# Layout and initialisation of the forget-gate decay operands (`sel`, `fneg`) used by the FoX attention score matmuls

A Trainium2 kernel in raw Bass, reviewed for correctness before it was run.

## The reference

~~~python
import jax, jax.numpy as jnp
from jax import lax
import numpy as np
D_MODEL = 1024
BATCH = 1
SEQ = 512
DEPTH = 1
CHUNK = 64
Q_BLOCK = 128
GLA_HEADS = 4
GLA_DK = 128
GLA_DV = 256
GLA_RANK = 16
GLA_TAU = 16.0
GLA_QK = GLA_HEADS * GLA_DK
GLA_V = GLA_HEADS * GLA_DV
FOX_HEADS = 8
FOX_HD = 128
FOX_W = FOX_HEADS * FOX_HD
N_EXPERTS = 32
TOP_K = 4
D_FF = 1024
SWIGLU_LIMIT = 7.0
SWIGLU_ALPHA = 1.702
MOE_BLOCK = 128
LN_EPS = 1e-5
DEEPNORM_ALPHA = (2 * DEPTH) ** 0.25
DEEPNORM_BETA = (8 * DEPTH) ** -0.25
IN_SPLITS = (GLA_QK, GLA_QK, GLA_V, GLA_RANK, GLA_V, FOX_W, FOX_W, FOX_W, FOX_HEADS, D_MODEL, D_MODEL)
IN_COLS = sum(IN_SPLITS)
kernel_name = "gla_fox_gated_hybrid_moe_deepnorm"
def split_cols(t, sizes):
    idx, acc = [], 0
    for s in sizes[:-1]:
        acc += s
        idx.append(acc)
    return jnp.split(t, idx, axis=-1)
def layer_norm(x, g, b):
    xf = x.astype(jnp.float32)
    mu = jnp.mean(xf, axis=-1, keepdims=True)
    var = jnp.mean(jnp.square(xf - mu), axis=-1, keepdims=True)
    y = (xf - mu) * lax.rsqrt(var + LN_EPS) * g.astype(jnp.float32) + b.astype(jnp.float32)
    return y.astype(x.dtype)
def gla_branch(q, k, v, gate_low, r, w_gate_up, b_gate, g_norm):
    B, S, _ = q.shape
    n = S // CHUNK
    f32 = jnp.float32
    log_a = jax.nn.log_sigmoid((gate_low @ w_gate_up + b_gate).astype(f32)) / GLA_TAU
    qh = q.astype(f32).reshape(B, n, CHUNK, GLA_HEADS, GLA_DK) * (GLA_DK ** -0.5)
    kh = k.astype(f32).reshape(B, n, CHUNK, GLA_HEADS, GLA_DK)
    vh = v.astype(f32).reshape(B, n, CHUNK, GLA_HEADS, GLA_DV)
    la = log_a.reshape(B, n, CHUNK, GLA_HEADS, GLA_DK)
    cum = jnp.cumsum(la, axis=2)
    total = cum[:, :, -1]
    k_dec = kh * jnp.exp(total[:, :, None] - cum)
    d_state = jnp.einsum('bnchk,bnchv->bnhkv', k_dec, vh)
    def step(state, inp):
        dec, ds = inp
        new = jnp.exp(dec)[..., None] * state + ds
        return new, new
    s0 = jnp.zeros((B, GLA_HEADS, GLA_DK, GLA_DV), f32)
    _, states = lax.scan(step, s0, (jnp.moveaxis(total, 1, 0), jnp.moveaxis(d_state, 1, 0)))
    states = jnp.moveaxis(states, 0, 1)
    o = jnp.einsum('bnchk,bnhkv->bnchv', qh, states)
    o = o * lax.rsqrt(jnp.mean(jnp.square(o), axis=-1, keepdims=True) + LN_EPS) * g_norm.astype(f32)
    o = o.reshape(B, S, GLA_V) * jax.nn.silu(r.astype(f32))
    return o.astype(q.dtype)
def fox_branch(q, k, v, f_logit):
    B, S, _ = q.shape
    f32 = jnp.float32
    qh = q.reshape(B, S, FOX_HEADS, FOX_HD).transpose(0, 2, 1, 3)
    kh = k.reshape(B, S, FOX_HEADS, FOX_HD).transpose(0, 2, 1, 3)
    vh = v.reshape(B, S, FOX_HEADS, FOX_HD).transpose(0, 2, 1, 3)
    cum_f = jnp.cumsum(jax.nn.log_sigmoid(f_logit.astype(f32)), axis=1).transpose(0, 2, 1)
    scale = FOX_HD ** -0.5
    outs = []
    for i in range(S // Q_BLOCK):
        lo, hi = i * Q_BLOCK, (i + 1) * Q_BLOCK
        s = jnp.einsum('bhqd,bhkd->bhqk', qh[:, :, lo:hi], kh[:, :, :hi]).astype(f32) * scale
        s = s + cum_f[:, :, lo:hi, None] - cum_f[:, :, None, :hi]
        causal = (lo + jnp.arange(Q_BLOCK))[:, None] >= jnp.arange(hi)[None, :]
        p = jax.nn.softmax(jnp.where(causal, s, -jnp.inf), axis=-1)
        outs.append(jnp.einsum('bhqk,bhkd->bhqd', p.astype(vh.dtype), vh[:, :, :hi]))
    o = jnp.concatenate(outs, axis=2)
    return o.transpose(0, 2, 1, 3).reshape(B, S, FOX_W)
def moe_ffn(h, w_router, b_router, w_gate_up, b_gate_up, w_down, b_down):
    B, S, D = h.shape
    T = B * S
    xt = h.reshape(T, D)
    logits = (xt @ w_router + b_router).astype(jnp.float32)
    top_val, top_idx = lax.top_k(logits, TOP_K)
    gates = jax.nn.softmax(top_val, axis=-1)
    A = T * TOP_K
    flat_e = top_idx.reshape(A)
    flat_tok = jnp.repeat(jnp.arange(T, dtype=jnp.int32), TOP_K)
    flat_g = gates.reshape(A)
    order = jnp.argsort(flat_e)
    se = flat_e[order]
    counts = jnp.bincount(flat_e, length=N_EXPERTS)
    starts = jnp.cumsum(counts) - counts
    padded = (counts + MOE_BLOCK - 1) // MOE_BLOCK * MOE_BLOCK
    pad_ends = jnp.cumsum(padded)
    pad_starts = pad_ends - padded
    dest = pad_starts[se] + jnp.arange(A, dtype=jnp.int32) - starts[se]
    n_blocks = (A + N_EXPERTS * (MOE_BLOCK - 1) + MOE_BLOCK - 1) // MOE_BLOCK
    P = n_blocks * MOE_BLOCK
    slot_tok = jnp.zeros((P,), jnp.int32).at[dest].set(flat_tok[order])
    slot_g = jnp.zeros((P,), jnp.float32).at[dest].set(flat_g[order])
    blk_start = jnp.arange(n_blocks, dtype=jnp.int32) * MOE_BLOCK
    blk_e = jnp.minimum(jnp.sum(blk_start[:, None] >= pad_ends[None, :], axis=1), N_EXPERTS - 1)
    xs = xt[slot_tok].reshape(n_blocks, MOE_BLOCK, D)
    def expert_block(args):
        xb, e = args
        gu = xb @ w_gate_up[e] + b_gate_up[e]
        gate = jnp.minimum(gu[:, :D_FF], SWIGLU_LIMIT)
        up = jnp.clip(gu[:, D_FF:], -SWIGLU_LIMIT, SWIGLU_LIMIT)
        glu = gate * jax.nn.sigmoid(SWIGLU_ALPHA * gate)
        return ((up + 1.0) * glu) @ w_down[e] + b_down[e]
    ys = lax.map(expert_block, (xs, blk_e)).reshape(P, D)
    ys = ys * slot_g[:, None].astype(ys.dtype)
    out = jax.ops.segment_sum(ys, slot_tok, num_segments=T)
    return out.reshape(B, S, D)
def setup_inputs(seed: int = 0) -> dict:
    key = jax.random.key(seed)
    ks = jax.random.split(key, 24)
    L, D, E = DEPTH, D_MODEL, N_EXPERTS
    nrm = lambda k, shape: jax.random.normal(k, shape, jnp.float32)
    col_scale = np.ones((IN_COLS,), np.float32)
    off = 2 * GLA_QK
    col_scale[off:off + GLA_V] = DEEPNORM_BETA
    off = 2 * GLA_QK + GLA_V + GLA_RANK + GLA_V + 2 * FOX_W
    col_scale[off:off + FOX_W] = DEEPNORM_BETA
    w_in = nrm(ks[1], (L, D, IN_COLS)) * (D ** -0.5) * jnp.asarray(col_scale)
    return {
        "x": nrm(ks[0], (BATCH, SEQ, D)),
        "ln_in_g": 1.0 + 0.02 * nrm(ks[2], (D,)),
        "ln_in_b": 0.02 * nrm(ks[3], (D,)),
        "w_in": w_in,
        "w_gla_gate_up": nrm(ks[4], (L, GLA_RANK, GLA_QK)) * (GLA_RANK ** -0.5),
        "b_gla_gate": 1.0 + 0.5 * nrm(ks[5], (L, GLA_QK)),
        "g_gla_norm": 1.0 + 0.02 * nrm(ks[6], (L, GLA_DV)),
        "b_forget": 4.0 + 0.5 * nrm(ks[7], (L, FOX_HEADS)),
        "w_gla_proj": nrm(ks[8], (L, GLA_V, D)) * (GLA_V ** -0.5) * DEEPNORM_BETA,
        "w_fox_proj": nrm(ks[9], (L, FOX_W, D)) * (FOX_W ** -0.5) * DEEPNORM_BETA,
        "w_out": nrm(ks[10], (L, D, D)) * (D ** -0.5) * DEEPNORM_BETA,
        "ln_mix_g": 1.0 + 0.02 * nrm(ks[11], (L, D)),
        "ln_mix_b": 0.02 * nrm(ks[12], (L, D)),
        "w_router": nrm(ks[13], (L, D, E)) * (D ** -0.5),
        "b_router": 0.01 * nrm(ks[14], (L, E)),
        "w_gate_up": nrm(ks[15], (L, E, D, 2 * D_FF)) * (D ** -0.5) * DEEPNORM_BETA,
        "b_gate_up": 0.02 * nrm(ks[16], (L, E, 2 * D_FF)),
        "w_down": nrm(ks[17], (L, E, D_FF, D)) * (D_FF ** -0.5) * DEEPNORM_BETA,
        "b_down": 0.02 * nrm(ks[18], (L, E, D)),
        "ln_ffn_g": 1.0 + 0.02 * nrm(ks[19], (L, D)),
        "ln_ffn_b": 0.02 * nrm(ks[20], (L, D)),
    }
def reference(x, ln_in_g, ln_in_b, w_in, w_gla_gate_up, b_gla_gate, g_gla_norm, b_forget,
              w_gla_proj, w_fox_proj, w_out, ln_mix_g, ln_mix_b, w_router, b_router,
              w_gate_up, b_gate_up, w_down, b_down, ln_ffn_g, ln_ffn_b):
    h = layer_norm(x, ln_in_g, ln_in_b)
    for l in range(DEPTH):
        proj = h @ w_in[l]
        (gq, gk, gv, g_low, g_r, fq, fk, fv, f_f, z_gla, z_fox) = split_cols(proj, IN_SPLITS)
        y_gla = gla_branch(gq, gk, gv, g_low, g_r, w_gla_gate_up[l], b_gla_gate[l], g_gla_norm[l]) @ w_gla_proj[l]
        y_fox = fox_branch(fq, fk, fv, f_f + b_forget[l]) @ w_fox_proj[l]
        mixed = jax.nn.sigmoid(z_gla) * y_gla + jax.nn.sigmoid(z_fox) * y_fox
        h = layer_norm(DEEPNORM_ALPHA * h + mixed @ w_out[l], ln_mix_g[l], ln_mix_b[l])
        ffn = moe_ffn(h, w_router[l], b_router[l], w_gate_up[l], b_gate_up[l], w_down[l], b_down[l])
        h = layer_norm(DEEPNORM_ALPHA * h + ffn, ln_ffn_g[l], ln_ffn_b[l])
    return h
_drawn_inputs = setup_inputs
def setup_inputs(seed=0):
    import zlib
    import numpy as np
    out = dict(_drawn_inputs(seed))
    spreads = {}
    factors = {'w_gla_gate_up': 4.491,
     'g_gla_norm': 29.232,
     'b_forget': 57.112,
     'b_router': 6.92,
     'b_gate_up': 8.0,
     'b_down': 6.319,
     'ln_ffn_g': 8.042,
     'ln_ffn_b': 8.362,
     'w_fox_proj': 3.687}
    for name, (base, spread) in spreads.items():
        noise = np.random.default_rng([zlib.crc32(name.encode()), seed]).standard_normal(out[name].shape)
        drawn = base * np.exp(spread * noise) if base else spread * noise
        out[name] = __import__('jax').numpy.asarray(drawn.astype(out[name].dtype))
    for name, factor in factors.items():
        out[name] = (out[name] * factor).astype(out[name].dtype)
    return out
~~~

## The kernel before

This version passed the check below.

Parts that the change does not touch are left out, as marked.

~~~python
import numpy as np
import concourse.bass as bass
from concourse import mybir
ALU = mybir.AluOpType
ACT = mybir.ActivationFunctionType
F32 = mybir.dt.float32
F32R = mybir.dt.float32r
BF16 = mybir.dt.bfloat16
I32 = mybir.dt.int32
U32 = mybir.dt.uint32
AX_X = mybir.AxisListType.X
P = 128
D = 1024
T = 512
TT = T // P
KT = D // P
CHUNK = 64
NCH = T // CHUNK
GH, GDK, GDV = 4, 128, 256
RANK = 16
TAU = 16.0
FH, FHD = 8, 128
E = 32
TOPK = 4
FF = 1024
LIMIT, SLOPE = 7.0, 1.702
EPS = 1e-5
ALPHA = 2.0 ** 0.25
BIG = 4096.0
OVMAX = 16
C_GQ, C_GK, C_GV = 0, GH * GDK, 2 * GH * GDK
C_LOW = C_GV + GH * GDV
C_R = C_LOW + RANK
C_FQ = C_R + GH * GDV
C_FK = C_FQ + FH * FHD
C_FV = C_FK + FH * FHD
C_FF = C_FV + FH * FHD
C_ZG = C_FF + FH
C_ZF = C_ZG + D
CW = 256
CE = KT * CW
RAW, SPL = 4, 3
XRAW, XSPL = 6, 4
DENSE = [("gk", j, "w_in", C_GK + CW * j) for j in range(2)]
DENSE += [("gv", j, "w_in", C_GV + CW * j) for j in range(4)]
DENSE += [("gq", j, "w_in", C_GQ + CW * j) for j in range(2)]
DENSE += [("gr", j, "w_in", C_R + CW * j) for j in range(4)]
DENSE += [("fv", j, "w_in", C_FV + CW * j) for j in range(4)]
for _j in range(4):
    DENSE += [("fq", _j, "w_in", C_FQ + CW * _j), ("fk", _j, "w_in", C_FK + CW * _j)]
DENSE += [("zg", j, "w_in", C_ZG + CW * j) for j in range(4)]
DENSE += [("zf", j, "w_in", C_ZF + CW * j) for j in range(4)]
NPROJ = len(DENSE)
DENSE += [("gp", j, "w_gla_proj", CW * j) for j in range(4)]
DENSE += [("fp", j, "w_fox_proj", CW * j) for j in range(4)]
NCD = len(DENSE)
DENSE += [("wo", _j, "w_out", CW * _j) for _j in range(4)]
ND = len(DENSE)
BY_TOKEN = ("gk", "gv", "fv")
GLA0 = 16
FSLOT = 30
ATT0 = 36
ATT_SLOTS = 16
GRS0 = 56
GUC, DNC = KT, 4
STEPC = GUC + DNC
NMAIN = E * STEPC
BODY_USES = STEPC // XRAW
PER_SLOT = ND // RAW
DVE_BODY_LINKS = 5
DVE_OV_LINKS = 1
class Steps:
    def __init__(self, engine, sem, start):
        self.engine, self.sem, self.start, self.used = engine, sem, start, 0
    def link(self, instruction):
        self.used += 1
        instruction.then_inc(self.sem, 1)
        self.engine.wait_ge(self.sem, self.start + self.used)
    def mark(self, instruction):
        self.used += 1
        instruction.then_inc(self.sem, 1)
    def join(self):
        self.engine.wait_ge(self.sem, self.start + self.used)
def build(nc, a, out):
    base = -(-nc.sbuf_base // 128) * 128
    def at(name, kb, shape, dtype=F32):
        return nc.alloc_sbuf_tensor_at(name, shape, dtype, offset=base + int(kb * 1024))
    raw = at("raw", 0, [P, RAW, CE])
    whi = at("whi", 32, [P, SPL, CE], F32R)
    wlo = at("wlo", 56, [P, SPL, CE], F32R)
    hT_hi = at("hT_hi", 80, [P, KT, T], F32R)
    hT_lo = at("hT_lo", 96, [P, KT, T], F32R)
    xt = at("xt", 112, [P, TT, D])
    lnin_g = at("lnin_g", 128, [P, D])
    lnin_b = at("lnin_b", 132, [P, D])
    gv = at("gv", 112, [P, TT, GH * GDV])
    gk = at("gk", 128, [P, TT, GH * GDK])
    gq = at("gq", 136, [P, GH, T])
    fqk = [at(f"fqk{b}", 112 + 8 * b, [P, 2, 2, T]) for b in range(2)]
    probs = at("probs", 128, [P, 2, T])
    probsT = at("probsT", 132, [P, 2, T])
    fneg = at("fneg", 136, [64, T], F32R)
    mix = at("mix", 112, [P, KT, T])
    szf = at("szf", 128, [P, KT, T])
    mix_hi = at("mix_hi", 96, [P, KT, T], F32R)
    mix_lo = at("mix_lo", 112, [P, KT, T], F32R)
    raw_lo = at("raw_lo", 0, [P, RAW, CE], F32R)
    gr = at("gr", 144, [P, KT, T])
    gr_hi = at("gr_hi", 160, [P, KT, T], F32R)
    gr_lo = at("gr_lo", 144, [P, KT, T], F32R)
    fv = at("fv", 160, [P, FH, TT, FHD])
    foxT = at("foxT", 176, [P, FH, T])
    foxT_lo = at("foxT_lo", 176, [P, FH, T], F32R)
    la = at("la", 160, [P, TT, GH * GDK])
    gtmp = at("gtmp", 168, [P, 2, T])
    smT = at("smT", 172, [33, T])
    w_up = at("w_up", 174, [33, T])
    state = at("state", 176, [P, NCH, GDV])
    osq = at("osq", 184, [P, 2, T])
    orstd = at("orstd", 188, [P, T])
    otmp = at("otmp", 190, [P, T])
    ftmp = at("ftmp", 188, [64, T], F32R)
    bias_raw = at("bias_raw", 176, [P, 768])
    bias_hi = at("bias_hi", 179, [P, 768], F32R)
    bias_lo = at("bias_lo", 182, [P, 768], F32R)
    h2 = at("h2", 80, [P, TT, D])
    lnmix_g = at("lnmix_g", 160, [P, D])
    lnmix_b = at("lnmix_b", 164, [P, D])
    h2T = at("h2T", 128, [P, KT, T])
    posm = at("posm", 104, [P, TT, E + 2])
    vals = at("vals", 105, [P, TT, E + 2, 4], F32R)
    gval = at("gval", 126, [P, TT, E])
    logits = at("logits", 112, [P, TT, E])
    top_v = at("top_v", 113, [P, TT, 8])
    top_i = at("top_i", 113.25, [P, TT, 8], U32)
    top_f = at("top_f", 113.5, [P, TT, 8])
    gate_e = at("gate_e", 113.75, [P, TT, TOPK])
    gate_s = at("gate_s", 114, [P, TT])
    gate_r = at("gate_r", 114.25, [P, TT])
    gates = at("gates", 114.5, [P, TT, TOPK])
    hot = at("hot", 115, [P, 3, TT, E, TOPK])
    member3 = at("member3", 121, [P, TT, 3 * E])
    posb = at("posb", 122.5, [P, TT, E])
    ovflag = at("ovflag", 123, [3 * E, 1])
    ovpre = at("ovpre", 123.25, [3 * E, 1])
    ovhot = at("ovhot", 123.5, [3 * E, OVMAX])
    ovtab = at("ovtab", 108, [1, 2 * OVMAX + 1], I32)
    lnffn_g = at("lnffn_g", 120, [P, D])
    lnffn_b = at("lnffn_b", 172, [P, D])
    raw2 = at("raw2", 128, [P, XRAW - RAW, CE])
    whi2 = at("whi2", 96, [P, CE], F32R)
    wlo2 = at("wlo2", 112, [P, CE], F32R)
    slots = at("slots", 124, [P, TT, P], F32R)
    xg = at("xg", 144, [P, D])
    xT_hi = at("xT_hi", 148, [P, KT, P], F32R)
    xT_lo = at("xT_lo", 152, [P, KT, P], F32R)
    gate_t = at("gate_t", 156, [P, FF])
    up_t = at("up_t", 160, [P, FF])
    act_t = at("act_t", 164, [P, FF])
    aT_hi = at("aT_hi", 168, [P, KT, P], F32R)
    y_t = at("y_t", 176, [P, D])
    bgu = at("bgu", 180, [P, 512], F32R)
    bdn = at("bdn", 182, [P, 512], F32R)
    aT_lo = at("aT_lo", 184, [P, KT, P], F32R)
    acc = at("acc", 80, [P, TT, D])
    ident = at("ident", 192, [P, P])
    suffix = at("suffix", 192.5, [P, P])
    incl = at("incl", 193, [P, P])
    strict = at("strict", 193.5, [P, P])
    ones = at("ones", 194, [P, P])
    ones_dv = at("ones_dv", 194.5, [P, P])
    negmask = at("negmask", 195, [P, P], BF16)
    ident_b = at("ident_b", 195.25, [P, P], BF16)
    iota = at("iota", 195.5, [P, T])
    w_rt = at("w_rt", 197.5, [P, KT, E])
    sm_raw = at("sm_raw", 198.5, [P, KT, RANK + FH])
    sm_hi = at("sm_hi", 199.25, [P, KT, RANK + FH], F32R)
    sm_lo = at("sm_lo", 200, [P, KT, RANK + FH], F32R)
    ones_r = at("ones_r", 200.75, [P, P], F32R)
    b_rt = at("b_rt", 201.25, [P, E])
    fl = at("fl", 201.375, [P, TT, FH])
    small = at("small", 201.75, [P, 256])
    sel = at("sel", 203, [64, FH * P], F32R)
    cut = [0]
    def vec(*shape):
        n = int(np.prod(shape))
        view = small[:, cut[0]:cut[0] + n]
        cut[0] += n
        if len(shape) == 1:
            return view
        names = "abc"[:len(shape)]
        return view.rearrange(f"p ({' '.join(names)}) -> p {' '.join(names)}", **dict(zip(names, shape)))
    stats = vec(TT, 12)
    mv = vec(TT, 2)
    rstd = vec(TT)
    decay = vec(GH, NCH)
    fcum = vec(TT, FH)
    lsf = vec(TT, FH)
    lst = vec(TT, FH)
    b_f = vec(FH)
    g_norm = vec(2)
    chunk_sel = vec(2)
    smax, snmax, ssum, srec = vec(2), vec(2), vec(2), vec(2)
    tokcode = vec(TT)
    spare = vec(1)
    lsum, lmean = vec(12), vec(2)
    lstd = vec(1)
    eps_f = vec(1)
    queue = vec(4, 2)
    ovexp = vec(1)
    eps_c = vec(1)
    ovbase = vec(1)
    gidx = at("gidx", 202.75, [P, 1], U32)
    didx = at("didx", 202.875, [P, 1], U32)
    psA = nc.alloc_psum_tensor("psA", [P, 4, 512], F32)
    psX = nc.alloc_psum_tensor("psX", [P, 4, 512], F32)
    psD, psT = psX[:, 0:2, :], psX[:, 2:4, :]
    h_dram = nc.dram_tensor("h_dram", [T, D], F32, kind="Internal").ap()
    h2_dram = nc.dram_tensor("h2_dram", [T, D], F32, kind="Internal").ap()
    acc_dram = nc.dram_tensor("acc_dram", [T + P, D], F32, kind="Internal").ap()
    bgu_dram = nc.dram_tensor("bgu_dram", [2, E * 2 * FF], F32R, kind="Internal").ap()
    bdn_dram = nc.dram_tensor("bdn_dram", [2, E * D], F32R, kind="Internal").ap()
    bgu_rows = bgu_dram.rearrange("s (e c) -> s e c", e=E)
    bdn_rows = bdn_dram.rearrange("s (e c) -> s e c", e=E)
    S = nc.alloc_semaphore
    const_ready = S("const_ready")
    w_up_zero, eps_ready = S("w_up_zero"), S("eps_ready")
    x_in = [S(f"x_in{t}") for t in range(TT)]
    lnin_in, small_in, params_in, bias_in = S("lnin_in"), S("small_in"), S("params_in"), S("bias_in")
    lnmix_in, lnffn_in = S("lnmix_in"), S("lnffn_in")
    raw_in = [S(f"raw_in{s}") for s in range(XRAW)]
    hi_ready, lo_ready = S("hi_ready"), S("lo_ready")
    small_hi, small_lo = S("small_hi"), S("small_lo")
    bias_hi_s, bias_lo_s, bias_out = S("bias_hi_s"), S("bias_lo_s"), S("bias_out")
    h_norm, h_turned, hT_hi_s, hT_lo_s, h_out, h_back = (
        S("h_norm"), S("h_turned"), S("hT_hi_s"), S("hT_lo_s"), S("h_out"), S("h_back"))
    half_done = S("half_done")
    act_half, dve_half = S("act_half"), S("dve_half")
    small_done, smT_evac = S("small_done"), S("smT_evac")
    fl_done, fl_evac = S("fl_done"), S("fl_evac")
    gate_pre, la_ln, la_ready = S("gate_pre"), S("la_ln"), S("la_ready")
    suf_done, kd_exp, kd_mul = S("suf_done"), S("kd_exp"), S("kd_mul")
    tot_done, dec_ready, lsf_ln, lsf_ready = S("tot_done"), S("dec_ready"), S("lsf_ln"), S("lsf_ready")
    lsf_in = S("lsf_in")
    ds_done, st_ready, go_done, gsq_done, gms_done, gla_out = (
        S("ds_done"), S("st_ready"), S("go_done"), S("gsq_done"), S("gms_done"), S("gla_out"))
    f_done, f_evac, fneg_zero, fneg_hi, fneg_lo = (
        S("f_done"), S("f_evac"), S("fneg_zero"), S("fneg_hi"), S("fneg_lo"))
    at_score, at_max, at_exp, at_prob, at_turn, at_probT, at_out, at_evac = (
        S("at_score"), S("at_max"), S("at_exp"), S("at_prob"), S("at_turn"), S("at_probT"),
        S("at_out"), S("at_evac"))
    h2_norm, h2_turned, h2T_evac, h2_out = S("h2_norm"), S("h2_turned"), S("h2T_evac"), S("h2_out")
    lg_done, ge_in, ge_exp = S("lg_done"), S("ge_in"), S("ge_exp")
    mem_ready, pos_done, flag_ready, pre_done, ovhot_ready, ovlist_done, routed = (
        S("mem_ready"), S("pos_done"), S("flag_ready"), S("pre_done"), S("ovhot_ready"),
        S("ovlist_done"), S("routed"))
    slot_ready, tab_done, tab_ready = S("slot_ready"), S("tab_done"), S("tab_ready")
    xg_in, xt_done, xT_hi_s, xT_lo_s = S("xg_in"), S("xt_done"), S("xT_hi_s"), S("xT_lo_s")
    tile_used = S("tile_used")
    bdn_scaled = S("bdn_scaled")
    fox_hi, fox_lo = S("fox_hi"), S("fox_lo")
    gr_hi_s, gr_lo_s = S("gr_hi_s"), S("gr_lo_s")
    wo_hi_s, wo_lo_s, mix_hi_s, mix_lo_s = S("wo_hi_s"), S("wo_lo_s"), S("mix_hi_s"), S("mix_lo_s")
    wo_done, wo_evac = S("wo_done"), S("wo_evac")
    gu_done, up_ev = S("gu_done"), S("up_ev")
    gate_min, silu_done, act_ready = S("gate_min"), S("silu_done"), S("act_ready")
    aturn_done, aT_hi_s, aT_lo_s = S("aturn_done"), S("aT_hi_s"), S("aT_lo_s")
    dn_done, y_ready, y_out = S("dn_done"), S("y_ready"), S("y_out")
    gathers, scatters = S("gathers"), S("scatters")
    bgu_in, bdn_in = S("bgu_in"), S("bdn_in")
    acc_in = [S(f"acc_in{t}") for t in range(TT)]
    acc_out, last_in, last_ready, last_out = S("acc_out"), S("last_in"), S("last_ready"), S("last_out")
    fin_ready, fin_out, over_done = S("fin_ready"), S("fin_out"), S("over_done")
    dve_seq, act_seq, fin_seq = S("dve_seq"), S("act_seq"), S("fin_seq")
    var_ready, std_ready, gsqrt_done = S("var_ready"), S("std_ready"), S("gsqrt_done")
    h_tiles = h_dram.rearrange("(t p) d -> t p d", p=P)
    h2_tiles = h2_dram.rearrange("(t p) d -> t p d", p=P)
    x_tiles = a["x"][0].rearrange("(t p) d -> t p d", p=P)
    out_tiles = out[0].rearrange("(t p) d -> t p d", p=P)
    acc_tiles = acc_dram.rearrange("(t p) d -> t p d", p=P)
    w_gu, w_dn = a["w_gate_up"][0], a["w_down"][0]
    def bcast(vector, n=D):
        return vector.rearrange("(a d) -> a d", a=1).to_broadcast([P, n])
    def raw_wait(eng, c):
        eng.wait_ge(raw_in[c % RAW], 16 * (c // RAW + 1))
    def xraw_wait(eng, slot, uses):
        eng.wait_ge(raw_in[slot], 16 * ((PER_SLOT if slot < RAW else 0) + uses))
    def wo_high(j):
        return (whi if j % 2 == 0 else wlo)[:, (NCD - SPL + j // 2) % SPL, :]
    def evac_sem(c):
        return act_half if c < NPROJ else dve_half
    def evac_count(c):
        return 2 * (c + 1) if c < NPROJ else 2 * (c - NPROJ + 1)
    def tile_slot(c):
        return (GUC + c) % XRAW
    def tile_uses(i, c):
        return BODY_USES * (i - 1) + (GUC + c) // XRAW + 1
    def tile_no(i, c):
        return STEPC * (i - 1) + GUC + c
    def xraw(slot):
        return raw[:, slot, :] if slot < RAW else raw2[:, slot - RAW, :]
    def xsplit(c):
        ss = c % XSPL
        return (whi[:, ss, :], wlo[:, ss, :]) if ss < SPL else (whi2[:], wlo2[:])
    def attention_tiles(s):
        pair, q = divmod(s, TT)
        return [(2 * pair, q), (2 * pair + 1, TT - 1 - q)]
    def chunk_state(n):
        col = (n // 2 % 2) * GDV
        return psX[:, 2 * (n % 2) + n // 4, col:col + GDV]
    block = nc.Block()
    block.__enter__()
    @block.sync
    def _(sp):
        for t in range(TT):
            sp.dma_start(xt[:, t, :], x_tiles[t]).then_inc(x_in[t], 16)
        sources = {n: a[n][0] for n in ("w_in", "w_gla_proj", "w_fox_proj", "w_out")}
        for c, (kind, j, source, col) in enumerate(DENSE):
            if c >= RAW:
                o = c - RAW
                sp.wait_ge(hi_ready, o + 1)
                sp.wait_ge(lo_ready, o + 1)
            src = sources[source].rearrange("(k p) c -> p k c", p=P)[:, :, col:col + CW]
            sp.dma_start(raw[:, c % RAW, :].rearrange("p (k c) -> p k c", k=KT), src).then_inc(raw_in[c % RAW], 16)
        def load_gu(e, c, slot):
            sp.dma_start(xraw(slot), w_gu[e, c * P:(c + 1) * P, :]).then_inc(raw_in[slot], 16)
        def load_dn(e, q, slot):
            src = w_dn[e, 2 * q * P:2 * (q + 1) * P, :].rearrange("(k p) c -> p k c", p=P)
            sp.dma_start(xraw(slot).rearrange("p (k c) -> p k c", k=2), src).then_inc(raw_in[slot], 16)
        def after(n):
            sp.wait_ge(lo_ready, NCD + n + 1)
        for c in range(GUC):
            if c < RAW:
                sp.wait_ge(wo_done, TT)
            elif c < XRAW:
                sp.wait_ge(lg_done, TT)
            else:
                after(c - XRAW)
            load_gu(0, c, c % XRAW)
        def body(i):
            for c in range(STEPC):
                after(tile_no(i, c) - XRAW)
                if c < GUC:
                    load_gu(i, c, tile_slot(c))
                else:
                    load_dn(i - 1, c - GUC, tile_slot(c))
        with sp.Fori(1, E) as i:
            body(i)
        for q in range(DNC):
            after(tile_no(E, q) - XRAW)
            load_dn(E - 1, q, tile_slot(q))
        def finish(n):
            for t in range(TT):
                sp.dma_start(acc[:, t, :], acc_tiles[t]).then_inc(acc_in[t], 16)
            for t in range(TT):
                sp.wait_ge(fin_ready, TT * n + t + 1)
                sp.dma_start(out_tiles[t], acc[:, t, :]).then_inc(fin_out, 16)
            sp.wait_ge(fin_out, 16 * TT * (n + 1))
        sp.wait_ge(y_out, 16 * (E - 1))
        finish(0)
        sp.wait_ge(routed, 1)
        count = sp.value_load(ovtab[0:1, 2 * OVMAX:2 * OVMAX + 1], min_val=0, max_val=OVMAX)
        with sp.If(count > 0):
            with sp.Fori(0, count) as j:
                e = sp.value_load(ovtab[0:1, bass.ds(j, 1)], min_val=0, max_val=E - 1)
                for c in range(STEPC):
                    after(NMAIN + STEPC * j + c - XRAW)
                    if c < GUC:
                        load_gu(e, c, c % XRAW)
                    else:
                        load_dn(e, c - GUC, c % XRAW)
            sp.wait_ge(over_done, 1)
            sp.wait_ge(last_out, 16)
            finish(1)
    @block.gpsimd
    def _(pool):
        g = nc.gpsimd
        g.memset(eps_c, EPS).then_inc(eps_ready, 1)
        g.memset(eps_f, EPS / ALPHA ** 2).then_inc(eps_ready, 1)
        g.memset(w_up[:], 0.0).then_inc(w_up_zero, 1)
        marks = Steps(pool, const_ready, 0)
        for t, v in ((ident, 0.0), (ident_b, 0.0), (suffix, 1.0), (incl, 1.0), (strict, 1.0), (ones, 1.0),
                     (ones_dv, 1.0 / GDV), (negmask, 0.0), (smT, 1.0)):
            marks.mark(g.memset(t[:], v))
        for t in (ones_r, sel):
            marks.mark(g.memset(t[:].bitcast(F32), 1.0))
        marks.link(g.memset(chunk_sel, 0.0))
        for b in range(3):
            marks.link(g.memset(ovbase[E * b:E * (b + 1)], float(P * (b + 1))))
            marks.link(g.iota(ovexp[E * b:E * (b + 1)], [[0, 1]], base=0, channel_multiplier=1,
                              allow_small_or_imprecise_dtypes=True))
        marks.mark(g.iota(iota[:], [[1, T]], base=0, channel_multiplier=0, allow_small_or_imprecise_dtypes=True))
        marks.mark(g.iota(tokcode, [[P, TT]], base=-int(BIG), channel_multiplier=1,
                          allow_small_or_imprecise_dtypes=True))
        marks.mark(g.iota(spare, [[0, 1]], base=T, channel_multiplier=1, allow_small_or_imprecise_dtypes=True))
        marks.join()
        sel_of = lambda t, pattern, op, fill, base_, mult: marks.mark(
            g.affine_select(out=t, in_=t, pattern=pattern, compare_op=op, fill=fill, base=base_,
                            channel_multiplier=mult))
        sel_of(ident[:], [[-1, P]], ALU.not_equal, 1.0, 0, 1)
        sel_of(suffix[:], [[-1, P]], ALU.is_gt, 0.0, 0, 1)
        sel_of(incl[:], [[1, P]], ALU.is_ge, 0.0, 0, -1)
        sel_of(strict[:], [[1, P]], ALU.is_gt, 0.0, 0, -1)
        sel_of(negmask[:], [[-1, P]], ALU.is_ge, -1e30, 0, 1)
        sel_of(ident_b[:], [[-1, P]], ALU.not_equal, 1.0, 0, 1)
        marks.join()
        for r in range(2):
            marks.link(g.affine_select(out=sel[32 * r:32 * (r + 1)].rearrange("p (h c) -> p h c", h=FH),
                                       in_=sel[32 * r:32 * (r + 1)].bitcast(F32).rearrange("p (h c) -> p h c", h=FH),
                                       pattern=[[1, FH], [0, P]], compare_op=ALU.is_equal, fill=0.0, base=0,
                                       channel_multiplier=-1))
        marks.join()
        marks.link(g.memset(suffix[CHUNK:P, 0:CHUNK], 0.0))
        marks.link(g.memset(chunk_sel[0:CHUNK, 0:1], 1.0))
        marks.link(g.memset(chunk_sel[CHUNK:P, 1:2], 1.0))
        build.const_total = marks.used
        for t in range(TT):
            pool.wait_ge(h_norm, t + 1)
            g.dma_start(h_tiles[t], xt[:, t, :]).then_inc(h_out, 16)
        pool.wait_ge(bias_hi_s, 1)
        pool.wait_ge(bias_lo_s, 1)
        for s, part in enumerate((bias_hi, bias_lo)):
            g.dma_start(bgu_dram[s].rearrange("(p c) -> p c", p=P), part[:, 0:512]).then_inc(bias_out, 16)
            g.dma_start(bdn_dram[s].rearrange("(p c) -> p c", p=P), part[:, 512:768]).then_inc(bias_out, 16)
        pool.wait_ge(h_out, 16 * TT)
        pool.wait_ge(half_done, 2 * NCD)
        for t in range(TT):
            g.dma_start(h2[:, t, :], h_tiles[t]).then_inc(h_back, 16)
        g.dma_start(lnmix_g[:], bcast(a["ln_mix_g"][0])).then_inc(lnmix_in, 16)
        g.dma_start(lnmix_b[:], bcast(a["ln_mix_b"][0])).then_inc(lnmix_in, 16)
        pool.wait_ge(h2_norm, 1)
        pool.wait_ge(bias_out, 64)
        g.memset(xg[:], 0.0).then_inc(const_ready, 1)
        for t in range(TT):
            pool.wait_ge(h2_norm, t + 1)
            g.dma_start(h2_tiles[t], h2[:, t, :]).then_inc(h2_out, 16)
        pool.wait_ge(h2_out, 16 * TT)
        pool.wait_ge(const_ready, build.const_total + 1)
        for t in range(TT):
            g.dma_start(acc_tiles[t], h2[:, t, :]).then_inc(acc_out, 16)
        g.dma_start(acc_tiles[TT], h2[:, 0, :]).then_inc(acc_out, 16)
        token_bound, row_bound = pool.to_reg(T - 1), pool.to_reg(T + P - 1)
        def gather(tables, turned):
            pool.wait_ge(tab_ready, tables)
            if turned is not None:
                pool.wait_ge(xt_done, turned)
            pool.sem_inc(gathers, 1)
            g.indirect_dma_start(xg[:], None, h2_dram, bass.IndirectOffsetOnAxis(ap=gidx[:, 0:1], axis=0),
                                 bounds_check=token_bound, oob_is_err=False).then_inc(xg_in, 16)
        def scatter(i):
            pool.wait_ge(y_ready, i + 1)
            if isinstance(i, int) and i == 0:
                pool.wait_ge(acc_out, 16 * (TT + 1))
            else:
                pool.wait_ge(y_out, 16 * i)
            pool.sem_inc(scatters, 1)
            g.indirect_dma_start(acc_dram, bass.IndirectOffsetOnAxis(ap=didx[:, 0:1], axis=0), y_t[:], None,
                                 bounds_check=row_bound, oob_is_err=True, compute_op=ALU.add).then_inc(y_out, 16)
        def load_bgu(e):
            for part in range(2):
                g.dma_start(bgu[part:P:32, :], bgu_rows[part, e, :].rearrange("(n c) -> n c", c=512)).then_inc(bgu_in, 16)
        def load_bdn(e):
            for part in range(2):
                g.dma_start(bdn[part:64:32, :], bdn_rows[part, e, :].rearrange("(n c) -> n c", c=512)).then_inc(bdn_in, 16)
        gather(1, None)
        load_bgu(0)
        load_bdn(0)
        pool.wait_ge(routed, 1)
        g.dma_start(lnffn_g[:], bcast(a["ln_ffn_g"][0])).then_inc(lnffn_in, 16)
        g.dma_start(lnffn_b[:], bcast(a["ln_ffn_b"][0])).then_inc(lnffn_in, 16)
        gather(2, 1)
        pool.wait_ge(gu_done, 1)
        load_bgu(1)
        gather(3, 2)
        def body(i, last):
            if not last:
                pool.wait_ge(gu_done, i + 1)
                load_bgu(i + 1)
                gather(i + 3, i + 2)
            scatter(i - 1)
            load_bdn(i)
        body(1, False)
        with pool.Fori(2, E - 1) as i:
            body(i, False)
        body(E - 1, True)
        pool.wait_ge(tab_ready, E + 3)
        pool.wait_ge(y_out, 16 * (E - 1))
        pool.wait_ge(xt_done, E)
        pool.sem_inc(gathers, 1)
        g.indirect_dma_start(xg[:], None, acc_dram, bass.IndirectOffsetOnAxis(ap=didx[:, 0:1], axis=0),
                             bounds_check=row_bound, oob_is_err=True).then_inc(last_in, 16)
        pool.wait_ge(last_ready, 1)
        pool.wait_ge(fin_out, 16 * TT)
        pool.sem_inc(scatters, 1)
        g.indirect_dma_start(out[0], bass.IndirectOffsetOnAxis(ap=didx[:, 0:1], axis=0), up_t[:], None,
                             bounds_check=token_bound, oob_is_err=False).then_inc(last_out, 16)
        pool.wait_ge(last_out, 16)
        count = pool.value_load(ovtab[0:1, 2 * OVMAX:2 * OVMAX + 1], min_val=0, max_val=OVMAX)
        with pool.If(count > 0):
            scatter(E - 1)
            with pool.Fori(0, count) as j:
                e = pool.value_load(ovtab[0:1, bass.ds(j, 1)], min_val=0, max_val=E - 1)
                gather(E + 4 + j, E + 1 + j)
                load_bgu(e)
                load_bdn(e)
                scatter(E + j)
    @block.scalar
    def _(act):
        s_ = nc.scalar
        seq = Steps(act, act_seq, 0)
        act.dma_start(lnin_g[:], bcast(a["ln_in_g"])).then_inc(lnin_in, 16)
        act.dma_start(lnin_b[:], bcast(a["ln_in_b"])).then_inc(lnin_in, 16)
        def dense_hi(c):
            raw_wait(act, c)
            if c >= SPL:
                act.wait_ge(half_done, 2 * (c - SPL + 1))
            s_.copy(whi[:, c % SPL, :], raw[:, c % RAW, :]).then_inc(hi_ready, 1)
        def h_hi(t):
            act.wait_ge(h_turned, t + 1)
            ps = psX[:, 2 * (t % 2):2 * (t % 2) + 2, :].rearrange("p b (k c) -> p (b k) c", k=4)
            s_.copy(hT_hi[:, :, t * P:(t + 1) * P], ps).then_inc(hT_hi_s, 1)
        def std(n):
            act.wait_ge(var_ready, n + 1)
            t = n % TT
            s_.activation(rstd[:, t:t + 1], mv[:, t, 1:2], ACT.Sqrt, bias=eps_c).then_inc(std_ready, 1)
        def final_std(n, t):
# ... lines 527 to 588 left out
        def hook(s):
# ... lines 590 to 620 left out
            if s == FSLOT:
                act.wait_ge(f_done, 1)
                s_.copy(fcum, psX[:, 0, 0:TT * FH].rearrange("p (t h) -> p t h", t=TT)).then_inc(f_evac, 1)
                act.wait_ge(fneg_zero, 1)
                s_.activation(fneg[0:FH], psX[0:FH, 1, :], ACT.Copy, scale=-1.0)
                s_.activation(ftmp[32:32 + FH], psX[32:32 + FH, 1, :], ACT.Copy, scale=-1.0).then_inc(fneg_hi, 1)
            q = s - ATT0
# ... lines 628 to 745 left out
    def _(dve):
        v = nc.vector
        seq = Steps(dve, dve_seq, 0)
        def norm_stats(t, row, chain):
            chain.mark(v.bn_stats(stats[:, t, 0:6], row[:, 0:512]))
            chain.link(v.bn_stats(stats[:, t, 6:12], row[:, 512:1024]))
            v.bn_aggr(mv[:, t, :], stats[:, t, :]).then_inc(var_ready, 1)
# ... lines 753 to 786 left out
        def hook(s):
# ... lines 788 to 833 left out
            if s == FSLOT:
                dve.wait_ge(gla_out, GH)
                v.memset(fneg[:].bitcast(F32), 0.0).then_inc(fneg_zero, 1)
                dve.wait_ge(fneg_hi, 1)
                rows = slice(32, 32 + FH)
                v.scalar_tensor_tensor(fneg[rows], psX[rows, 1, :], -1.0, ftmp[rows].bitcast(F32), ALU.mult,
                                       ALU.subtract).then_inc(fneg_lo, 1)
            q = s - ATT0
# ... lines 842 to 916 left out
        dve.wait_ge(wo_done, TT)
        seq.mark(v.memset(vals[:].bitcast(F32), 0.0))
        seq.mark(v.memset(posm[:], -1.0))
        dve.wait_ge(lg_done, TT)
        for t in range(TT):
            seq.mark(v.tensor_tensor(logits[:, t, :], psA[:, 0, t * E:(t + 1) * E], b_rt[:], ALU.add))
        seq.join()
        for t in range(TT):
            seq.mark(v.max(top_v[:, t, :], logits[:, t, :]))
        seq.join()
        for t in range(TT):
            seq.mark(v.max_index(top_i[:, t, :], top_v[:, t, :], logits[:, t, :]))
            last = v.tensor_scalar(gate_e[:, t, :], top_v[:, t, 0:TOPK], top_v[:, t, 0:1], None, ALU.subtract)
        last.then_inc(ge_in, 1)
# ... lines 931 to 935 left out
        for t in range(TT):
            seq.mark(v.tensor_scalar(gates[:, t, :], gate_e[:, t, :], gate_r[:, t:t + 1], 1.0 / (SLOPE * ALPHA), ALU.mult,
                                     ALU.mult))
        seq.join()
        dve.wait_ge(const_ready, build.const_total)
        shape = [P, TT, E, TOPK]
        seq.link(v.tensor_tensor(hot[:, 0], iota[:, 0:E].unsqueeze(1).unsqueeze(3).broadcast_to(shape),
                                 top_f[:, :, 0:TOPK].unsqueeze(2).broadcast_to(shape), ALU.is_equal))
        seq.mark(v.tensor_tensor(hot[:, 2], hot[:, 0], gates[:].unsqueeze(2).broadcast_to(shape), ALU.mult))
        seq.link(v.tensor_reduce(member3[:, :, 0:E], hot[:, 0], AX_X, ALU.add))
        v.tensor_copy(member3[:, :, E:2 * E], member3[:, :, 0:E])
        v.tensor_copy(member3[:, :, 2 * E:3 * E], member3[:, :, 0:E]).then_inc(mem_ready, 1)
        seq.link(v.tensor_reduce(gval[:], hot[:, 2], AX_X, ALU.add))
        seq.link(v.tensor_copy(vals[:, :, 0:E, 2], gval[:]))
        seq.mark(v.tensor_tensor(vals[:, :, 0:E, 3], gval[:], vals[:, :, 0:E, 2].bitcast(F32), ALU.subtract))
        for t in range(TT):
            seq.mark(v.tensor_scalar(vals[:, t, 0:E, 0], member3[:, t, 0:E], tokcode[:, t:t + 1], None, ALU.mult))
        seq.link(v.tensor_scalar(posb[:], member3[:, :, 0:E], BIG, -BIG, ALU.mult, ALU.add))
        tile_lo(0, 0, 0)
# ... lines 955 to 967 left out
        def take_table(x, chain):
            dve.wait_ge(tab_done, x + 1)
            if not (isinstance(x, int) and x == 0):
                dve.wait_ge(xg_in, 16 * x)
            chain.mark(v.tensor_reduce(queue[:, 3, 1:2], psD[:, 0, 2:4], AX_X, ALU.add))
            chain.link(v.tensor_copy(queue[:, 3, 0:1], psD[:, 0, 0:1]))
            chain.mark(v.tensor_scalar(didx[:], queue[:, 0, 0:1], BIG, spare, ALU.add, ALU.min))
            v.tensor_scalar(gidx[:], psD[:, 0, 0:1], BIG, None, ALU.add).then_inc(tab_ready, 1)
        slot_rows(slice(0, 1), iota[:, 0:P])
# ... lines 977 to 1060 left out
        fin.link(v.scalar_tensor_tensor(row, psD.rearrange("p b c -> p (b c)"), queue[:, 0, 1:2], xg[:], ALU.mult, ALU.add))
        fin.mark(v.bn_stats(lsum[:, 0:6], row[:, 0:512]))
        fin.link(v.bn_stats(lsum[:, 6:12], row[:, 512:1024]))
        v.bn_aggr(lmean, lsum).then_inc(var_ready, 1)
# ... lines 1065 to 1070 left out
        with dve.If(count > 0):
            with dve.Fori(0, count) as j:
# ... lines 1073 to 1077 left out
                dve.wait_ge(tab_done, E + 3 + j)
                chain.mark(v.tensor_reduce(queue[:, 0, 1:2], psD[:, 0, 2:4], AX_X, ALU.add))
                chain.link(v.tensor_copy(queue[:, 0, 0:1], psD[:, 0, 0:1]))
                v.tensor_scalar(didx[:], queue[:, 0, 0:1], BIG, spare, ALU.add, ALU.min)
# ... lines 1082 to 1096 left out
    def _(pe):
# ... lines 1098 to 1154 left out
        def hook(s):
# ... lines 1156 to 1235 left out
            if 0 <= q < ATT_SLOTS:
# ... lines 1237 to 1241 left out
                for b, (h, t) in enumerate(attention_tiles(q)):
# ... lines 1243 to 1246 left out
                    mm(psX[:, b, 0:n], qk[:, 0, h % 2, t * P:(t + 1) * P], qk[:, 1, h % 2, 0:n], start=True, stop=False)
                    mm(psX[:, b, 0:n], sel[:, h * P:(h + 1) * P], fneg[:, 0:n], start=False, stop=False)
                    mm(psX[:, b, t * P:n], ident_b[:], negmask[:], start=False, stop=True).then_inc(at_score, 1)
            if 1 <= q < ATT_SLOTS + 1:
# ... lines 1251 to 1327 left out
        def gate_up_bias(i):
            pe.wait_ge(bgu_in, 32 * (i + 1))
            for b in range(4):
                rows = slice(32 * b, 32 * b + 2)
                ins = mm(psA[:, b, :], ones_r[rows, :], bgu[rows, :], start=False, stop=True)
            ins.then_inc(gu_done, 1)
        def down(n, c, q):
# ... lines 1335 to 1343 left out
        def down_bias(i):
            pe.wait_ge(bdn_in, 32 * (i + 1))
            for b in range(2):
                rows = slice(32 * b, 32 * b + 2)
                ins = mm(psD[:, b, :], ones_r[rows, :], bdn[rows, :], start=False, stop=True)
            ins.then_inc(dn_done, 1)
        def turn_x(x):
# ... lines 1351 to 1415 left out
_INS = ['x', 'ln_in_g', 'ln_in_b', 'w_in', 'w_gla_gate_up', 'b_gla_gate', 'g_gla_norm', 'b_forget', 'w_gla_proj',
        'w_fox_proj', 'w_out', 'ln_mix_g', 'ln_mix_b', 'w_router', 'b_router', 'w_gate_up', 'b_gate_up', 'w_down',
        'b_down', 'ln_ffn_g', 'ln_ffn_b']
def kernel(**inputs):
# ... lines 1420 to 1423 left out
    for name in _INS:
        array = np.ascontiguousarray(inputs[name])
        arrays[f"in_{name}"] = array
        args[name] = nc.dram_tensor(f"in_{name}", array.shape, mybir.dt.from_np(array.dtype),
                                    kind="ExternalInput").ap()
    out = nc.dram_tensor("out_h", (1, T, D), F32, kind="ExternalOutput").ap()
# ... lines 1430 to 1433 left out
~~~

## The change

The attention scores get their key-side decay term from a matmul of a head selector `sel` with the negated cumulative forget gate `fneg`, which holds a high part at rows 0–7 and a low part at rows 32–39. The change extends both operands from 64 to 128 partitions, so this matmul contracts over the full height of the array like the score matmul before it and the mask matmul after it. The added rows are zero in both operands and leave the sum as it was. The selector's lower half is still filled with ones and cut down by `affine_select`, while its upper half is cleared by a memset of its own.

~~~diff
--- before.py
+++ after.py
@@ -98,9 +98,9 @@
     gq = at("gq", 136, [P, GH, T])
     fqk = [at(f"fqk{b}", 112 + 8 * b, [P, 2, 2, T]) for b in range(2)]
     probs = at("probs", 128, [P, 2, T])
     probsT = at("probsT", 132, [P, 2, T])
-    fneg = at("fneg", 136, [64, T], F32R)
+    fneg = at("fneg", 136, [P, T], F32R)
     mix = at("mix", 112, [P, KT, T])
     szf = at("szf", 128, [P, KT, T])
     mix_hi = at("mix_hi", 96, [P, KT, T], F32R)
     mix_lo = at("mix_lo", 112, [P, KT, T], F32R)
@@ -179,9 +179,9 @@
     ones_r = at("ones_r", 200.75, [P, P], F32R)
     b_rt = at("b_rt", 201.25, [P, E])
     fl = at("fl", 201.375, [P, TT, FH])
     small = at("small", 201.75, [P, 256])
-    sel = at("sel", 203, [64, FH * P], F32R)
+    sel = at("sel", 203, [P, FH * P], F32R)
     cut = [0]
     def vec(*shape):
         n = int(np.prod(shape))
         view = small[:, cut[0]:cut[0] + n]
@@ -381,10 +381,11 @@
         marks = Steps(pool, const_ready, 0)
         for t, v in ((ident, 0.0), (ident_b, 0.0), (suffix, 1.0), (incl, 1.0), (strict, 1.0), (ones, 1.0),
                      (ones_dv, 1.0 / GDV), (negmask, 0.0), (smT, 1.0)):
             marks.mark(g.memset(t[:], v))
-        for t in (ones_r, sel):
-            marks.mark(g.memset(t[:].bitcast(F32), 1.0))
+        marks.mark(g.memset(ones_r[:].bitcast(F32), 1.0))
+        marks.mark(g.memset(sel[0:64].bitcast(F32), 1.0))
+        marks.mark(g.memset(sel[64:P].bitcast(F32), 0.0))
         marks.link(g.memset(chunk_sel, 0.0))
         for b in range(3):
             marks.link(g.memset(ovbase[E * b:E * (b + 1)], float(P * (b + 1))))
             marks.link(g.iota(ovexp[E * b:E * (b + 1)], [[0, 1]], base=0, channel_multiplier=1,
~~~

## The check

The check is the build for the chip, then a run in the instruction-level simulator with its race detector on. The run must end, and the outputs must be finite and agree with the reference within bounds. The ways it can end:

A. it passes
B. a data race: two accesses to the same memory (SBUF, PSUM or DRAM) that nothing orders, a PSUM bank conflict among them
C. a semaphore race: a wait that different increments can meet, or an increment or clear that is not ordered with a wait and can change what the wait sees
D. deadlock or hang: instructions wait on each other for ever, whether the build finds the cycle, the simulator stops, or the run times out
E. NaN or inf turns up in an output or on the way
F. wrong values: finite, but they differ from the reference by more than the check allows
G. a read of memory that was never written or still holds another tile's data, or an access out of bounds
H. the build refuses the kernel: no space, an operand or instruction that the hardware rules do not allow, or a check of the builder such as low-precision accumulation
I. the chip stops the program with an error

## The review, before the run

**Uninitialised reads, the main risk of widening.** `mm(psX[:, b, 0:n], sel[:, h * P:(h + 1) * P], fneg[:, 0:n], ...)` now reads partitions 64–127 of both operands.
- For `sel`, `g.memset(sel[64:P].bitcast(F32), 0.0)` writes all 1024 columns of those rows. Rows 0–63 get 1.0 as before.
- The two `affine_select` trips cover rows 0–31 and 32–63. They touch nothing above row 63, so the upper rows stay zero.
- For `fneg`, `v.memset(fneg[:].bitcast(F32), 0.0)` takes the whole tensor, so it now clears 128 rows by itself. The added products are 0·0, and no NaN can come in from unwritten or old bytes.

**Space and aliasing.**
- `sel` takes 8·128·4 = 4 KiB per partition, at 203–207 KiB. `small` ends at 202.75, and `gidx` and `didx` sit at 202.75 and 202.875. No other `at` call reaches 203, so the upper partitions were free. The per-partition footprint is unchanged.
- `fneg` takes 136–138 KiB. Its neighbour `probsT` ends at 136, and the two `fqk` buffers end at 120 and 128.
- Its aliases `gq`, `szf` and later `h2T` and `raw2` are 128-partition tensors. Their accesses already had to be ordered against `fneg` for rows 0–63.

**Reuse of `gq`.** `fneg` overlays `gq[:, 0, :]`. The memset follows `dve.wait_ge(gla_out, GH)`, which comes after the GLA output of all four heads. The PE reads of `gq` span all partitions in one instruction, so the order that protected the lower half protects the upper half.

**Reuse by `szf`.** The zf chunks are 28–31. At two halves per chunk they start at slot 56, while the last scores are at slot 36 + 15 = 51. PE issues those scores earlier in program order, and the `szf` writers already depended on that.

**Order from writer to PE for `fneg`.** The memset increments `fneg_zero`, and ACT waits for it before writing rows 0–7 and `ftmp`. `fneg_hi` then releases DVE, which writes rows 32–39 and increments `fneg_lo`. Rows 8–31 already reached PE as memset-only data through this chain. Rows 64–127 are written by that same memset.

**Semaphore counts.** The old loop made two marks, for `ones_r` and `sel`. The new code makes three. `Steps.mark` increments `used`, the `join` and `link` targets follow it, and `build.const_total = marks.used` is taken afterwards. The visible outside waits use `build.const_total` and `build.const_total + 1`, and both move with it. The vector and PE blocks are built after the gpsimd block, so they see the new total. Only a literal count in an omitted line could break this, and the `Steps` style makes that unlikely.

**Pool ordering.** The two memsets write disjoint partitions. `marks.join()` comes before the `affine_select` passes over `sel`, so stale reads between cores are excluded. Starting at partition 64 is already done by `suffix[CHUNK:P, ...]`.

**Operand rules.** The upper rows of `sel` are written only through a float32 view and then read as float32r. `ones_r` is built in the same way and feeds the bias matmuls, and `fneg` relied on a float32 memset too. K=128 with float32r is the shape of `whi` and `hT_hi`. Both operands start at partition 0 with 128 rows, and n is at most 512, one PSUM bank.

**PSUM.** The accumulation group still has one start and one stop, with the same 128 output partitions and columns. Contraction height does not alter which written-bits are set.

**Numerics.** The selector still picks row h and row 32+h. The sum remains high plus low of the negated cumulative gate. Extra zero terms are exact.

The place that deserves the least trust is an omitted wait on `const_ready` that might not use `const_total`.

Chances: A 94%, B 1.5%, C 0.5%, D 0.5%, E 0.5%, F 0.5%, G 1%, H 1.5%, I 0%.
Forecast: A.

## The result

The version failed with a data race.

~~~text
RaceCondition: Serialization hazard (Pool instruction with Q7 core 4 writing SBUF partitions 64-79 then Pool instruction with Q7 core 0 writing SBUF partitions 64-79): the earlier instruction is Pool instruction #17 and engine Pool is only synchronized with Pool instructions through #4 when the current instruction issues; two Q7 cores both reading, or both writing, the same 16 SBUF partitions at the same time can corrupt data and hang the Pool engine (seen on trn2 hardware). Make the Pool engine wait for the earlier instruction's completion before it issues the current one.
Earlier instruction:
I-584 :  PL Memset out=[dt.float32@ones_r_141_set:[[128, 128], [1, 128]]] mode=Const constant=1065353216  update:S[const_ready]++1
Current instruction:
I-586 :  PL Memset out=[dt.float32@sel_145_set+65536:[[1024, 64], [1, 1024]]] mode=Const constant=0  update:S[const_ready]++1
~~~

## The repair

A later version passed the same check. Against the failing version:

~~~diff
--- before.py
+++ after.py
@@ -376,21 +376,20 @@
     def _(pool):
         g = nc.gpsimd
         g.memset(eps_c, EPS).then_inc(eps_ready, 1)
         g.memset(eps_f, EPS / ALPHA ** 2).then_inc(eps_ready, 1)
         g.memset(w_up[:], 0.0).then_inc(w_up_zero, 1)
         marks = Steps(pool, const_ready, 0)
         for t, v in ((ident, 0.0), (ident_b, 0.0), (suffix, 1.0), (incl, 1.0), (strict, 1.0), (ones, 1.0),
                      (ones_dv, 1.0 / GDV), (negmask, 0.0), (smT, 1.0)):
             marks.mark(g.memset(t[:], v))
-        marks.mark(g.memset(ones_r[:].bitcast(F32), 1.0))
-        marks.mark(g.memset(sel[0:64].bitcast(F32), 1.0))
-        marks.mark(g.memset(sel[64:P].bitcast(F32), 0.0))
+        for t in (ones_r, sel):
+            marks.mark(g.memset(t[:].bitcast(F32), 1.0))
         marks.link(g.memset(chunk_sel, 0.0))
         for b in range(3):
             marks.link(g.memset(ovbase[E * b:E * (b + 1)], float(P * (b + 1))))
             marks.link(g.iota(ovexp[E * b:E * (b + 1)], [[0, 1]], base=0, channel_multiplier=1,
                               allow_small_or_imprecise_dtypes=True))
         marks.mark(g.iota(iota[:], [[1, T]], base=0, channel_multiplier=0, allow_small_or_imprecise_dtypes=True))
         marks.mark(g.iota(tokcode, [[P, TT]], base=-int(BIG), channel_multiplier=1,
                           allow_small_or_imprecise_dtypes=True))
         marks.mark(g.iota(spare, [[0, 1]], base=T, channel_multiplier=1, allow_small_or_imprecise_dtypes=True))
@@ -399,23 +398,23 @@
             g.affine_select(out=t, in_=t, pattern=pattern, compare_op=op, fill=fill, base=base_,
                             channel_multiplier=mult))
         sel_of(ident[:], [[-1, P]], ALU.not_equal, 1.0, 0, 1)
         sel_of(suffix[:], [[-1, P]], ALU.is_gt, 0.0, 0, 1)
         sel_of(incl[:], [[1, P]], ALU.is_ge, 0.0, 0, -1)
         sel_of(strict[:], [[1, P]], ALU.is_gt, 0.0, 0, -1)
         sel_of(negmask[:], [[-1, P]], ALU.is_ge, -1e30, 0, 1)
         sel_of(ident_b[:], [[-1, P]], ALU.not_equal, 1.0, 0, 1)
         marks.join()
-        for r in range(2):
+        for r in range(4):
             marks.link(g.affine_select(out=sel[32 * r:32 * (r + 1)].rearrange("p (h c) -> p h c", h=FH),
                                        in_=sel[32 * r:32 * (r + 1)].bitcast(F32).rearrange("p (h c) -> p h c", h=FH),
-                                       pattern=[[1, FH], [0, P]], compare_op=ALU.is_equal, fill=0.0, base=0,
-                                       channel_multiplier=-1))
+                                       pattern=[[1, FH], [0, P]], compare_op=ALU.is_equal, fill=0.0,
+                                       base=0 if r < 2 else -FH, channel_multiplier=-1))
         marks.join()
         marks.link(g.memset(suffix[CHUNK:P, 0:CHUNK], 0.0))
         marks.link(g.memset(chunk_sel[0:CHUNK, 0:1], 1.0))
         marks.link(g.memset(chunk_sel[CHUNK:P, 1:2], 1.0))
         build.const_total = marks.used
         for t in range(TT):
             pool.wait_ge(h_norm, t + 1)
             g.dma_start(h_tiles[t], xt[:, t, :]).then_inc(h_out, 16)
         pool.wait_ge(bias_hi_s, 1)
~~~

## Which parts matter

Each of these was run through the same check:

- only the part of the repair at lines 385 to 387 (from `marks.mark(g.memset(ones_r[:].bitcast(F32), 1.0))`) of the failing version: passed the check
- only the part of the repair at lines 408 to 412 (from `for r in range(2):`) of the failing version: failed with a data race, as before

## Why

**Cause.** The new line `marks.mark(g.memset(sel[64:P].bitcast(F32), 0.0))` starts at partition 64 and follows 128-partition memsets with no wait in between. Its bytes are touched by no earlier instruction. The conflict concerns which Q7 core serves which partitions.

**Which core writes what.** The message puts core 4 on partitions 64–79 in the earlier instruction, the memset of `ones_r` over 128 partitions from partition 0. In the memset of `sel[64:P]` it puts core 0 on the same partitions. Both fit a split into groups of 16 counted from the instruction's own start partition: group 4 is 0 + 4·16 = 64, and group 0 is 64 + 0 = 64. So two cores write one group of partitions, in different tensors. The tool objects to exactly that: "both reading, or both writing, the same 16 SBUF partitions at the same time". It names one group; by the same arithmetic cores 1 to 3 would meet cores 5 to 7 on partitions 80–127.

**Why nothing orders them.** `Steps.mark` only attaches an increment. Waits come from `link` and `join`. From the first memset of the pool block to the new line, every printed instruction uses `mark` or a plain `then_inc`. The first wait belongs to `marks.link(g.memset(chunk_sel, 0.0))`, the next instruction, and even that wait follows its memset. This agrees with the message, which says Pool is "only synchronized with Pool instructions through #4" while the earlier one is #17.

The version before had no such conflict. Its `sel` memset covered 64 partitions from partition 0, so cores 0 to 3 wrote the same groups as in the 128-partition memsets. In the printed code every Pool compute instruction that starts above partition 0 (`ovbase`, `ovexp`, `sel[32 * r:...]`, `suffix[CHUNK:P, ...]`, `chunk_sel[CHUNK:P, 1:2]`) comes after a wait and is itself a `link`.

**What the repair does.** The part at lines 385 to 387 restores `for t in (ones_r, sel):` with one whole-tensor memset each. `sel` now has 128 partitions, so the memset starts at 0 and core 4 writes 64–79 in both instructions. The two-core access no longer exists, so this is a cure and does not merely hide the access from the checker. This part alone passed.

The part at lines 408 to 412 alone failed as before, because it leaves the split memset in place. It has nothing to do with the race. It clears rows 64–127 of `sel`: with `base=-FH` the compared value is −8 + h − p, at most −1, so `is_equal` never holds and 0.0 is filled everywhere. Without it those rows stay 1.0, yet they are multiplied by rows of `fneg` that `v.memset(fneg[:].bitcast(F32), 0.0)` cleared. Their products are zero, which accords with the pass.

**Waits instead.** Keeping the split memset would need a wait before it and another after it. The `chunk_sel` memset covers all 128 partitions from 0 and would put core 4 back on 64–79 while the split memset may still be running. `marks.join()` before the line and `marks.link` on it would give these two waits; this was not run.

**Not settled.** The runs do not show whether the `chunk_sel` memset would have been reported next, since the message reports one hazard only. They do not show whether the simulated values of the failing version were right.

## On a chip

Yes, by the tool message: two Q7 cores writing the same 16 partitions at once "can corrupt data and hang the Pool engine (seen on trn2 hardware)". The Trainium skill's GPSIMD Engine Reference adds that consecutive Pool instructions are no barrier between cores, but it does not describe this case of two writers, and no chip run of this kernel is shown.

## The review in hindsight

The step that fell short is under Pool ordering: "The two memsets write disjoint partitions. `marks.join()` comes before the `affine_select` passes over `sel`, so stale reads between cores are excluded." Both sentences hold as far as they go, but there the two halves of `sel` were compared with each other, by the partitions they write, and with the later selects over `sel`. The memset of rows 64–127 was not compared with the 128-partition memsets of other tensors still in flight, and the review did not ask whether a core's partitions depend on where an instruction starts.

The next sentence, "Starting at partition 64 is already done by `suffix[CHUNK:P, ...]`", took a precedent without its ordering. That memset follows `marks.join()` and is a `link`; the new one is a `mark` after a run of marks. In the printed code every other Pool compute instruction with a non-zero start partition sits between waits, and this difference was visible before any run. The GPSIMD page's fixed mapping of cores to partitions would not have shown the conflict by itself.

The findings on `sel` and `fneg` being fully initialised, on the growth of `const_total` and on the zero terms are not contradicted: the repaired version keeps the wider operands and passes.

## What to carry to other kernels

When a Pool memset or select is split by partition range, check its start partition against every Pool instruction not yet waited for, whatever tensor that instruction touches. The message shown here puts core 0 on the first 16 partitions of the instruction, so two Pool instructions with different starts can bring two cores to the same partitions without sharing a byte. By the same arithmetic a start at partition 0 matches the cores of other instructions that start at 0; for an offset start, look for a wait both before and after it. When a precedent elsewhere in the kernel is cited, check that its waits are copied too.
